# A change to a kernel

A Trainium2 kernel in Tile. Each change is traced through the code before it is run; then its result is given, and at the end why.

## The inputs

From the reference program:

~~~python
D_MODEL = 1024
BATCH = 1
SEQ = 256
DEPTH = 2
GRID_W = 64
CTX_LEN = 256
NORM_EPS = 1e-6
D_FF = 4 * D_MODEL
N_MOD = 6
SSD_HEADDIM = 64
SSD_HEADS = 16
SSD_INNER = SSD_HEADS * SSD_HEADDIM
SSD_GROUPS = 4
SSD_STATE = 128
SSD_CHUNK = 128
SSD_XBC = SSD_INNER + 2 * SSD_GROUPS * SSD_STATE
CONV_K = 3
GLA_HEADS = 8
GLA_DK = 64
GLA_DV = 128
GLA_KEY = GLA_HEADS * GLA_DK
GLA_VAL = GLA_HEADS * GLA_DV
GLA_GATE_RANK = 16
GLA_GATE_NORM = 16.0
HGRN_HEADS = 8
HGRN_DK = 128
HGRN_DV = 128
HGRN_WIDTH = HGRN_HEADS * HGRN_DV
S5_GROUP = 16
S5_GROUPS = 24
S5_WIDTH = S5_GROUPS * S5_GROUP
S5_STATE = 64
LIN_CHUNK = 64
EVEN_SPLITS = (SSD_INNER, SSD_XBC, 2 * SSD_HEADS, GLA_KEY, GLA_KEY, GLA_VAL, 2 * GLA_GATE_RANK, GLA_VAL)
ODD_SPLITS = (HGRN_WIDTH, HGRN_WIDTH, 2 * HGRN_WIDTH, HGRN_WIDTH, S5_WIDTH)
EVEN_IN = sum(EVEN_SPLITS)
ODD_IN = sum(ODD_SPLITS)
EVEN_MIX = SSD_INNER + GLA_VAL
ODD_MIX = HGRN_WIDTH + S5_WIDTH
kernel_name = 'hybrid_ssd_gla_hgrn2_s5_dit'
~~~

The reference program's inputs, by name, type and shape:

~~~text
x: float32 [1, 256, 1024]
c: float32 [1, 1024]
ctx: float32 [1, 256, 1024]
c_ctx: float32 [1024]
ada_w: float32 [2, 1024, 6144]
ada_b: float32 [2, 6144]
norm1_w: float32 [2, 1024]
norm2_w: float32 [2, 1024]
ssd_gla_w_in: float32 [1, 1024, 6208]
ssd_conv_w: float32 [1, 3, 3, 2048]
ssd_conv_b: float32 [1, 2048]
ssd_dt_bias: float32 [1, 2, 16]
ssd_a_log: float32 [1, 2, 16]
ssd_d: float32 [1, 16]
ssd_norm_w: float32 [1, 1024]
gla_gate_w: float32 [1, 2, 16, 512]
gla_gate_b: float32 [1, 2, 512]
gla_norm_w: float32 [1, 128]
ssd_gla_w_out: float32 [1, 2048, 1024]
hgrn_s5_w_in: float32 [1, 1024, 5504]
hgrn_lb_logits: float32 [2, 2, 1024]
hgrn_norm_w: float32 [1, 128]
s5_a_re: float32 [1, 2, 24, 64]
s5_a_im: float32 [1, 2, 24, 64]
s5_log_dt: float32 [1, 2, 24]
s5_b_re: float32 [1, 24, 64, 16]
s5_b_im: float32 [1, 24, 64, 16]
s5_c_re: float32 [1, 24, 16, 64]
s5_c_im: float32 [1, 24, 16, 64]
s5_d: float32 [1, 384]
s5_glu_w: float32 [1, 384, 384]
s5_glu_b: float32 [1, 384]
hgrn_s5_w_out: float32 [1, 1408, 1024]
mlp_w1: float32 [2, 1024, 4096]
mlp_w2: float32 [2, 4096, 1024]
final_norm_w: float32 [1024]
~~~

## The kernel

This version passes the check below. Parts that the changes do not touch are left out, as marked.

~~~python
import math
from contextlib import ExitStack
import numpy as np
import concourse.bass as bass
import concourse.tile as tile
from concourse import mybir
F32 = mybir.dt.float32
F32R = mybir.dt.float32r
I32 = mybir.dt.int32
AF = mybir.ActivationFunctionType
ALU = mybir.AluOpType
MUL, ADD, SUB, MIN, MAX = ALU.mult, ALU.add, ALU.subtract, ALU.min, ALU.max
PSUM = bass.MemoryType.PSUM
P = 128
T = 512
DM = 1024
EPS = 1e-6
RAW, HL = 4, 4
PD, PQ = 4, 4
QB, HB = 3, 12
EB, UB = 2, 2
S5R = 3
CB = 4
NALT = 100
NID = 8
DTM = 11
NF = 2
HACT = 2
ZN = 3, 1, 2, 2
ADN = 0, 6, 11, 0
WA = 0, 1
QP = -2, 1, 2, 5
VP = -2, -1, 0, -1
GP = -1, 0, 4, 6
SP = -2, -1, 1, 3, 3, 5
def emit(tc, A, out):
    nc = tc.nc
    V, S, G, PE, Q = nc.vector, nc.scalar, nc.gpsimd, nc.tensor, nc.sync
    top = ExitStack()
    def pool(name, bufs=1, side=None, stack=top, space=None):
        kw = dict(name=name, bufs=bufs, reuse_waits="tile")
        if side:
            kw["side"] = side
        if space is not None:
            kw["space"] = space
        return stack.enter_context(tc.tile_pool(**kw))
    cp = pool("const")
    hp = pool("acts")
    wp = pool("weights")
    pd = pool("psd", bufs=PD, space=PSUM)
    pq = pool("pss", bufs=PQ, space=PSUM)
    def tl(p, shape, tag, dt=F32, bufs=None):
        kw = dict(tag=tag, name=tag)
        if bufs is not None:
            kw["bufs"] = bufs
        return p.tile(list(shape), dt, **kw)
    def ps_d():
        return tl(pd, [P, T], "psd")
    def ps_s():
        return tl(pq, [P, T], "pss")
    def act(out_, in_, func, scale=1.0, bias=0.0):
        S.activation(out=out_, in_=in_, func=func, scale=scale, bias=bias)
    def tt(eng, o, a, b, op):
        eng.tensor_tensor(out=o, in0=a, in1=b, op=op)
    def ts(eng, o, a, s1, op0, s2=None, op1=None):
        if op1 is None:
            eng.tensor_scalar(out=o, in0=a, scalar1=s1, scalar2=None, op0=op0)
        else:
            eng.tensor_scalar(out=o, in0=a, scalar1=s1, scalar2=s2, op0=op0, op1=op1)
    def stt(eng, o, a, s, b, op0, op1):
        eng.scalar_tensor_tensor(out=o, in0=a, scalar=s, in1=b, op0=op0, op1=op1)
    def mm(o, l, r, start=True, stop=True):
        PE.matmul(o, lhsT=l, rhs=r, start=start, stop=stop, skip_group_check=True)
    def mm3(o, l, r, start, stop):
        mm(o, l[0], r[0], start, False)
        mm(o, l[0], r[1], False, False)
        mm(o, l[1], r[0], False, stop)
    def tr(o, i, rows=P):
        PE.transpose(o, i, ident[:rows, :rows])
# ... lines 80 to 85 left out
    def asel(o, i, op, fill, base=0, cm=-1, pat=1):
        G.affine_select(out=o, in_=i, pattern=[[pat, P]], compare_op=op, fill=fill, base=base,
                        channel_multiplier=cm)
# ... lines 89 to 96 left out
    def cumsum(o, x, d):
        n = x.shape[0]
        o, x = (t_ if d == 0 else t_[:, ::-1] for t_ in (o, x))
        V.tensor_tensor_scan(out=o, data0=rz[:n], data1=x, initial=0.0, op0=MUL, op1=ADD)
    def rows(ap, pat, **kw):
        return ap.rearrange(pat, **kw)
# ... lines 103 to 116 left out
    def row(dst, ap):
        G.dma_start(out=dst, in_=ap)
# ... lines 119 to 143 left out
    def small_t(src, dst, n):
        ps = ps_s()
        tr(ps[:, :n], src[:n], n)
        V.tensor_copy(dst[:, :n], ps[:, :n])
    def sigmoid_(buf):
        act(buf, buf, AF.Exp, scale=-1.0)
        act(buf, buf, AF.Ln, bias=1.0)
        act(buf, buf, AF.Exp, scale=-1.0)
# ... lines 152 to 158 left out
    def conv_w(tap, m):
        r = tap * 16 + m
        return vC[:, r:r + 1] if r < P else vB[:, 64 + r - P:65 + r - P]
    lo_eng = [V]
    lo_n = [0]
    def wtile(W, k0, kt, c0, n):
        raw = tl(wp, [P, kt, n], "wraw", bufs=RAW)
        Q.dma_start(out=raw, in_=W[k0 * P:(k0 + kt) * P, c0:c0 + n].rearrange("(k p) c -> p k c", p=P))
        return wsplit(raw, kt, n)
    def wsplit(raw, kt, n):
        hi = tl(wp, [P, kt, n], "whi", F32R, bufs=HL)
        lo = tl(wp, [P, kt, n], "wlo", F32R, bufs=HL)
        act(hi, raw, AF.Copy)
        eng = lo_eng[lo_n[0] % len(lo_eng)]
        lo_n[0] += 1
        tt(eng, lo, raw, hi, SUB)
        return hi, lo
    def ada_steps(l, g3, scratch):
        ps = ps_s()
        for k in range(8):
            for hf in range(2):
                raw = tl(wp, [P, 1024], "wraw", bufs=RAW)
                c0 = g3 * 2048 + 1024 * hf
                Q.dma_start(out=raw, in_=A["ada_w"][l, k * P:(k + 1) * P, c0:c0 + 1024])
                for g in range(2):
                    gg = 2 * hf + g
                    PE.matmul(ps[32 * gg:32 * gg + 32], lhsT=cs[:, k], rhs=raw[:, g * T:(g + 1) * T],
                              start=(k == 0), stop=(k == 7), skip_group_check=True,
                              tile_position=(0, 32 * gg))
            yield
        sb = scratch()
        act(sb, ps, AF.Copy)
        yield
        p2 = ps_s()
        for b in range(4):
            tr(p2[:, b * P:(b + 1) * P], sb[:, b * P:(b + 1) * P])
        src = p2.rearrange("p (b g r) -> p g b r", b=4, r=32)[:, :, :, 0:2]
        bias = vA[:, l * 48 + g3 * 16:l * 48 + g3 * 16 + 16].rearrange("p (g b) -> p g b", g=4)
        dst = mod[l][:, g3 * 16:g3 * 16 + 16].rearrange("p (g b) s -> p g b s", g=4)
# ... lines 198 to 200 left out
    def ada_all(scratch, *lg):
        for l, g3 in lg:
            yield from ada_steps(l, g3, scratch)
    def step(it, n=1):
        for _ in range(n):
            next(it, None)
    def drain(it):
        for _ in it:
            pass
    def mod_scale(o, l, which, ks):
        j = 8 if which == 1 else 32
        w = vA[:, 96 + 16 * (which - 1) + 8 * l:104 + 16 * (which - 1) + 8 * l]
        for s in range(2):
            stt(V, o[:, ks, s], mod[l][:, j:j + 8, s][:, ks], 1.0, w[:, ks], ADD, MUL)
    HALF = {1: slice(0, 256), 0: slice(256, 512)}
    def norm(pl, src, l, which, t0=0):
# ... lines 217 to 220 left out
        sh = mod[l][:, 0:8] if which == 1 else mod[l][:, 24:32]
        cut = lambda s: slice(HALF[s].start - t0, HALF[s].stop - t0)
        def stats(s, eng=None):
            ssq = ps_s()
            for k in range(8):
                sq = tl(pl, [P, 256], "nsa" if eng and k == 0 else "nsq", bufs=2)
                act(sq, src(k, cut(s)), AF.Square)
                if eng is None:
                    mm(ssq[:, :256], ones, sq, k == 0, k == 7)
                elif k == 0:
                    acc = sq
                else:
                    tt(eng, acc, acc, sq, ADD)
            if eng:
                mm(ssq[:, :256], ones, acc)
            r = rstd[s] = tl(pl, [P, 256], f"nrs{s}")
            act(r, ssq[:, :256], AF.Ln, scale=1.0 / DM, bias=eps)
            act(r, r, AF.Exp, scale=-0.5)
        def apply(s, ks=slice(0, 8)):
            if ks.start not in have:
                have.add(ks.start)
                mod_scale(scl, l, which, ks)
            a = cut(s)
            for k in range(ks.start, ks.stop):
                xh = tl(pl, [P, 256], "nxh", bufs=3)
                tt(V, xh, src(k, a), rstd[s], MUL)
                sc_, sh_ = scl[:, k, s:s + 1], sh[:, k, s:s + 1]
                act(hi[:, k, a], xh, AF.Identity, scale=sc_, bias=sh_)
                if k % NALT == 0:
                    act(xh, xh, AF.Identity, scale=sc_, bias=sh_)
                else:
                    ts(V, xh, xh, sc_, MUL, sh_, ADD)
                tt(V, lo[:, k, a], xh, hi[:, k, a], SUB)
        return (hi, lo), stats, apply
    def gemm_f(ps, w, xs, first=True, last=True):
        n_ = len(xs)
        for k, x in enumerate(xs):
            mm3(ps, (w[0][:, k], w[1][:, k]), x, first and k == 0, last and k == n_ - 1)
    def by_halves(jobs, mid=None):
        pss = [ps_d() for _ in jobs]
        for s in (1, 0):
            for ps, (w, xs, put) in zip(pss, jobs):
                gemm_f(ps[:, HALF[s]], w, xs(HALF[s]))
                put(s, ps)
            if s == 1 and mid:
                mid()
    def ktiles(x, a=slice(None)):
        return [(x[0][:, k, a], x[1][:, k, a]) for k in range(x[0].shape[1])]
    def gemm_t(W, c0, x, toks, put):
        w = [wtile(W, 4 * i, 4, c0, 256) for i in range(2)]
        for i, pair in enumerate(toks):
            ps = ps_d()
            for j, tok in enumerate(pair):
                t_ = slice(tok * P, (tok + 1) * P)
                for k in range(8):
                    wk = w[k // 4]
                    mm3(ps[:, 256 * j:256 * j + 256], (x[0][:, k, t_], x[1][:, k, t_]),
                        (wk[0][:, k % 4], wk[1][:, k % 4]), k == 0, k == 7)
            put(i, ps)
    xd = tc.dram_tile([8, P, T], F32, name="xd")
    xd2 = tc.dram_tile([8, P, 256], F32, name="xd2")
    acd = tc.dram_tile([2, 16, T], F32, name="acd")
    w1d = tc.dram_tile([2, 2, P, 12, P], F32, name="w1d")
    cld = tc.dram_tile([2, 2, P, 12, P], F32, name="cld")
    kcd = tc.dram_tile([384, 240], F32, name="kcd")
    phd = tc.dram_tile([3, P, 24, 64], F32, name="phd")
    def s5_setup(stack, side, eng):
        pl = pool("s5p", stack=stack, side=side)
        qb = ExitStack()
        plb = pool("s5ph", stack=qb, side=side)
        n_ = [0]
        def sm(shape=(P, 24)):
            n_[0] += 1
            return tl(pl, list(shape), f"v{n_[0]}")
        pr = sm((P, P))
        V.memset(pr, 0.0)
        S.dma_start(out=pr[0:24], in_=A["s5_a_re"][0].rearrange("d (a t) p -> (d a) (t p)", t=2))
        S.dma_start(out=pr[24:48], in_=A["s5_a_im"][0].rearrange("d (a t) p -> (d a) (t p)", t=2))
        ld = sm((24, 2, 1))
        S.dma_start(out=ld[:, :, 0], in_=A["s5_log_dt"][0].rearrange("d (a t) -> (d a) t", t=2))
        lr = sm((24, 2, 64))
        V.tensor_copy(lr, ld.to_broadcast([24, 2, 64]))
        bs = [sm((P, 12, 16)) for _ in range(2)]
        crow = [[sm((96, 2, 64)) for _ in range(2)] for _ in range(2)]
        for i, n_k in enumerate(("re", "im")):
            src = A["s5_b_" + n_k][0].rearrange("(a t) p c -> t p a c", t=2)
            for t2 in range(2):
                S.dma_start(out=bs[i][64 * t2:64 * t2 + 64], in_=src[t2])
            src = A["s5_c_" + n_k][0].rearrange("(a t) c p -> a c t p", t=2)
            for a in range(12):
                S.dma_start(out=crow[i][a // 6][16 * (a % 6):16 * (a % 6) + 16], in_=src[a])
        yield
        ps = ps_s()
# ... lines 314 to 317 left out
        are, aim, ldt = pv[:, 0:24], pv[:, 24:48], pv[:, 48:72]
        MAGIC = 12582912.0
        def rnd(o, x, c):
            ts(V, o, x, c, MUL)
            ts(V, o, o, MAGIC, ADD)
            ts(V, o, o, -MAGIC, ADD)
        def split(c, bits, n):
            r, parts = c, []
            for _ in range(n - 1):
                e_ = math.floor(math.log2(abs(r))) - bits + 1
                q_ = math.floor(r / 2.0 ** e_) * 2.0 ** e_
                parts.append(q_)
                r -= q_
            return parts + [r]
        def minus_k(r, k, parts):
            for c in parts:
                stt(V, r, k, -c, r, MUL, ADD)
        def vexp(o, x):
            k, r, q_ = sm(), sm(), sm()
            ki = tl(pl, [P, 24], f"vi{n_[0]}", I32)
            V.tensor_copy(r, x)
            ts(V, r, r, -87.0, MAX, 88.0, MIN)
            rnd(k, r, 1.0 / math.log(2.0))
            minus_k(r, k, split(math.log(2.0), 12, 3))
            ts(V, q_, r, 1.0 / 5040.0, MUL)
            for c in (720.0, 120.0, 24.0, 6.0, 2.0, 1.0):
                stt(V, q_, q_, 1.0 / c, r, ADD, MUL)
            ts(V, q_, q_, 1.0, ADD)
            ts(V, k, k, 127.0, ADD, 8388608.0, MUL)
            V.tensor_copy(ki, k)
            tt(V, o, q_, ki.bitcast(F32), MUL)
        delta, mag, x, cth, sth = sm(), sm(), sm(), sm(), sm()
        vexp(delta, ldt)
# ... lines 351 to 355 left out
        for mult in (4096.0, 1.0):
            rnd(k, x, 1.0 / (two_pi * mult))
            minus_k(x, k, [p_ * mult for p_ in split(two_pi, 11, 4)])
        ts(V, x, x, -math.pi, MAX, math.pi, MIN)
        ts(V, x, x, 0.5, MUL)
        tt(V, y2, x, x, MUL)
        f_ = math.factorial
        ts(V, s_, y2, 1.0 / f_(13), MUL)
        for n in (11, 9, 7, 5, 3):
            stt(V, s_, s_, (-1.0) ** ((n - 1) // 2) / f_(n), y2, ADD, MUL)
        stt(V, s_, s_, 1.0, x, ADD, MUL)
        ts(V, c_, y2, -1.0 / f_(14), MUL)
        for n in (12, 10, 8, 6, 4, 2):
            stt(V, c_, c_, (-1.0) ** (n // 2) / f_(n), y2, ADD, MUL)
        ts(V, c_, c_, 1.0, ADD)
        stt(V, sth, s_, 2.0, c_, MUL, MUL)
# ... lines 372 to 379 left out
        den, m1_, zr, zi, t_ = sm(), sm(), sm(), sm(), sm()
# ... lines 381 to 383 left out
        V.reciprocal(out=den, in_=den)
# ... lines 385 to 394 left out
        def cmul(orr, oi, ar, ai, br, bi, shape, nbi=None, eng=eng):
            n_e = int(np.prod(shape))
            names = " ".join(f"x{i}" for i in range(len(shape)))
            dims = {f"x{i}": v_ for i, v_ in enumerate(shape)}
            a_, b_ = (tl(plc, [P, 768], n)[:, :n_e].rearrange(f"p ({names}) -> p {names}", **dims) for n in ("cma", "cmb"))
            tt(eng, a_, ar, br, MUL)
            tt(eng, b_, ai, bi, MUL)
            tt(eng, orr, a_, b_, SUB)
            tt(eng, a_, ar, bi if nbi is None else nbi, MUL)
            tt(eng, b_, ai, br, MUL)
            tt(eng, oi, a_, b_, ADD if nbi is None else SUB)
        def pwr(i, j, n):
            cmul(pw[0][:, :, i + 1:i + 1 + n], pw[1][:, :, i + 1:i + 1 + n],
                 pw[0][:, :, 1:1 + n], pw[1][:, :, 1:1 + n],
                 pw[0][:, :, j:j + 1].to_broadcast([P, 24, n]), pw[1][:, :, j:j + 1].to_broadcast([P, 24, n]),
                 (24, n))
# ... lines 411 to 445 left out
        BB = [tl(pl, [P, 24, 16], f"BB{i}") for i in range(2)]
# ... lines 447 to 451 left out
        for _ in range(NID):
# ... lines 453 to 466 left out
        for d in range(2):
# ... lines 468 to 477 left out
            for a0 in range(0, 12, 4):
                sl = slice(a0, a0 + 4)
                Wt = [tl(pl, [P, 4, 8, 16], f"wt{i}") for i in range(2)]
                CL = [tl(pl, [P, 4, 9, 16], f"cl{i}") for i in range(2)]
# ... lines 482 to 511 left out
        G.dma_start(out=kcd.rearrange("(a p) x -> p a x", p=P), in_=kc.rearrange("p a j c -> p a (j c)"))
    def s5_run(pl, h, dst):
# ... lines 514 to 516 left out
        def put_u(f):
            def put(s, ps):
                a = HALF[s]
                if s == 0:
                    act(usb[:, f], ps[:, a], AF.Copy)
                V.tensor_copy(uj[:, f, :, a.start // 8:a.stop // 8], ps[:, a].rearrange("p (m j) -> p j m", j=8))
            return put
        by_halves([(wtile(W1i, 0, 8, 5120 + P * f, P), lambda a: ktiles(h, a), put_u(f)) for f in range(3)])
        ud = tc.dram_tile([384, 8, 64], F32, name="ud")
        U = tl(pl, [P, 24, 64], "U")
        S.dma_start(out=ud.rearrange("(a p) j m -> p a j m", p=P), in_=uj)
# ... lines 528 to 586 left out
        pss = [ps_s() for _ in range(2)]
        for t2 in range(2):
            TT = ring()
# ... lines 590 to 596 left out
        for d in range(2):
            for i in range(2):
                CL = ring()
# ... lines 600 to 620 left out
        S.dma_start(out=yj, in_=yd.rearrange("(a p) j m -> p a j m", p=P))
# ... lines 622 to 629 left out
        c0 = 2.0 * math.sqrt(2.0 / math.pi)
# ... lines 631 to 635 left out
        S.dma_start(out=gwt, in_=A["s5_glu_w"][0].rearrange("(k p) c -> p k c", p=P))
# ... lines 637 to 649 left out
        ps = ps_s()
# ... lines 651 to 656 left out
    W0 = A["ssd_gla_w_in"][0]
    W1i = A["hgrn_s5_w_in"][0]
# ... lines 659 to 662 left out
        ps = ps_s()
# ... lines 664 to 675 left out
        p2 = ps_s()
# ... lines 677 to 700 left out
    xtm = tl(xp, [P, 4, DM], "xtm")
    lay = ExitStack()
    l0 = pool("l0", stack=lay)
    vtm = tl(l0, [P, 4, DM], "vtm")
    sr = tl(l0, [P, 4, DM], "sr")
# ... lines 706 to 711 left out
    def dt_proj():
        raw = tl(wp, [P, 8, P], "wraw", bufs=RAW)
        V.memset(raw, 0.0)
        for i, c0 in enumerate((3072, 3088, 5152, 5168)):
            Q.dma_start(out=raw[:, :, 32 * i:32 * i + 16], in_=W0[:, c0:c0 + 16].rearrange("(k p) c -> p k c", p=P))
        w = wsplit(raw, 8, P)
        ps = ps_d()
        gemm_f(ps, w, ktiles(h))
        act(dlr, ps, AF.Copy)
# ... lines 721 to 749 left out
        sg = src
# ... lines 751 to 789 left out
        S.dma_start(out=acd[d], in_=ac[32 * d:32 * d + 16])
    dtm, acm, wts, eac, etot = (tl(s1, [P, 4, 64], n) for n in ("dtm", "acm", "wts", "eac", "etot"))
    ddt = tl(s1, [P, 4, 16], "ddt")
    ps = ps_s()
# ... lines 794 to 798 left out
    ps = ps_s()
# ... lines 800 to 816 left out
    def bcol(t, c, lo_, n, w):
        return t[:, c, lo_:lo_ + n].unsqueeze(2).to_broadcast([P, n, w])
    def state(d, c, prev):
        xw = tl(s2, [P, DM], "xw", bufs=1)
        tt(G, xw.rearrange("p (h d) -> p h d", h=16), xtm[:, c].rearrange("p (h d) -> p h d", h=16),
           bcol(wts, c, 32 * d, 16, 64), MUL)
        o = tl(s2, [P, DM], f"H{d}", bufs=2)
        for hf in range(2):
            ps = ps_s()
            for g in range(2):
                gg = 2 * hf + g
                mm(ps[:, 256 * g:256 * g + 256], btm[:, c, gg * P:(gg + 1) * P], xw[:, gg * 256:gg * 256 + 256])
            oh = o[:, hf * T:(hf + 1) * T]
            if prev is None:
                act(oh, ps, AF.Copy)
            else:
                tt(V, oh.rearrange("p (h d) -> p h d", h=8),
                   prev[:, hf * T:(hf + 1) * T].rearrange("p (h d) -> p h d", h=8),
                   bcol(etot, c, 32 * d + 8 * hf, 8, 64), MUL)
                tt(V, oh, oh, ps, ADD)
        return o
    def scan_out(c, hs):
# ... lines 839 to 841 left out
        Ssb = tl(s2, [P, 4, P], "Ssb", bufs=1)
        act(Ssb, S_ps.rearrange("p (g i) -> p g i", g=4), AF.Copy)
        sdt = tl(s2, [P, 4, P], "y", bufs=2)
        tt(G, sdt, Ssb, ident.unsqueeze(1).to_broadcast([P, 4, P]), MUL)
        sd = tl(s2, [P, 4, 1], "sd")
        V.tensor_reduce(out=sd, in_=sdt, axis=mybir.AxisListType.X, op=ADD)
# ... lines 848 to 851 left out
        for hf in range(2):
            yI = ps_s()
            for g in (2 * hf, 2 * hf + 1):
                R = []
# ... lines 856 to 858 left out
                X = tl(s2, [P, 4, P], "X")
                W_ = tl(s2, [P, 4, P], "W")
# ... lines 861 to 870 left out
                        act(X[:, h_], R[1][:, h_], AF.Identity, bias=nac[:, c, col:col + 1])
                    else:
                        ts(V, X[:, h_], R[1][:, h_], acm[:, c, 32 + col:33 + col], SUB)
                    stt(V, X[:, h_], R[0][:, h_], acm[:, c, col:col + 1], X[:, h_], SUB, MIN)
                act(X, X, AF.Exp)
                tt(V, X, X, W_, MUL)
                for h_ in range(4):
                    hh = 4 * g + h_
                    o_ = (g % 2) * 256 + h_ * 64
                    for q_ in (0, 64):
                        PE.matmul(yI[q_:q_ + 64, o_:o_ + 64], lhsT=X[:, h_, q_:q_ + 64], rhs=xtm[:, c, hh * 64:hh * 64 + 64], start=True, stop=True, skip_group_check=True, tile_position=(0, q_))
                yield
            xs = xtm[:, c, hf * T:(hf + 1) * T]
            xs3 = xs.rearrange("p (h d) -> p h d", h=8)
            tt(G, xs3, xs3, dsk[:, 8 * hf:8 * hf + 8].unsqueeze(2).to_broadcast([P, 8, 64]), MUL)
            tt(V, xs, xs, yI, ADD)
            for d in range(2):
                if hs[d] is None:
                    continue
                yX = ps_s()
                for g in range(2):
                    gg = 2 * hf + g
                    mm(yX[:, 256 * g:256 * g + 256], cT[:, gg, c * P:(c + 1) * P], hs[d][:, gg * 256:gg * 256 + 256])
                t1 = tl(s2, [P, T], "y", bufs=2)
                tt(V, t1.rearrange("p (h d) -> p h d", h=8), yX.rearrange("p (h d) -> p h d", h=8),
                   bcol(eac, c, 32 * d + 8 * hf, 8, 64), MUL)
                tt(G, xs, xs, t1, ADD)
    def silu_ps(pl, ps, tag, bufs):
        sg = tl(pl, [P, T], tag, bufs=bufs)
        ts(V, sg, ps, -44.0, MAX)
        sigmoid_(sg)
        tt(V, sg, sg, ps, MUL)
        return sg
    PAIRS = ((0, 1), (2, 3))
    def two(t):
        return t.rearrange("p (t c) -> p t c", t=2)
    scr = [lambda: tl(s2, [P, T], "y", bufs=2)]
    adn = [0]
    def counted(it):
        for _ in it:
            adn[0] += 1
            yield
    ad = counted(ada_all(lambda: scr[0](), (0, 1), (0, 2)))
    def v_r_proj():
        for ch in range(4):
            def put(i, ps, ch=ch):
                act(vtm[:, 2 * i:2 * i + 2, 256 * ch:256 * ch + 256], two(ps), AF.Copy)
            gemm_t(W0, 4128 + 256 * ch, h, PAIRS, put)
            yield
        for ch in range(4):
            def put(i, ps, ch=ch):
                sg = sr[:, 2 * i:2 * i + 2, 256 * ch:256 * ch + 256]
                ts(V, sg, two(ps), -44.0, MAX)
                sigmoid_(sg)
                tt(V, sg, sg, two(ps), MUL)
            gemm_t(W0, 5184 + 256 * ch, h, PAIRS, put)
            yield
    fill = v_r_proj()
    f1 = state(0, 0, None)
    b1 = state(1, 1, None)
    step(fill)
    def run_out(c, hs):
        for i, _ in enumerate(scan_out(c, hs)):
            if i % 2 == 1:
                step(fill)
    f2 = state(0, 1, f1)
    b2 = state(1, 0, b1)
    run_out(0, (None, b1))
    run_out(1, (f1, None))
    f3 = state(0, 2, f2)
    b3 = state(1, 3, b2)
    run_out(2, (f2, b3))
    run_out(3, (f3, b2))
    vr = fill
    s2s.close()
    ssd.close()
    def both(gens):
        out_, live = [None, None], [0, 1]
        while live:
            for d in list(live):
                try:
                    next(gens[d])
                except StopIteration as e_:
                    out_[d] = e_.value
                    live.remove(d)
        return out_
    def lin_elem(pl, d, gc, q_, k_, kscal, esc, o0, nm):
        no = 4 - o0
        n = no * P
        cumsum(gc, gc, d)
        yield
        g3 = gc.rearrange("p (c t) -> p c t", t=P)
        last, mid = (P - 1, 63) if d == 0 else (0, 64)
        v3 = lambda t, m=no: t[:, :m * P].rearrange("p (c t) -> p c t", t=P)
        ke = tl(pl, [P, T], "ke", bufs=EB)
        ns = 3 if d == 0 else 4
# ... lines 967 to 980 left out
        act(kt, gm, AF.Exp, scale=-esc)
        tt(V, qt, q_, qt, MUL)
        yield
        el, em = (tl(pl, [P, 4, 1], n_, bufs=2) for n_ in ("el", "em"))
        act(el, g3[:, :, last:last + 1], AF.Exp, scale=esc)
        act(em, g3[:, :, mid:mid + 1], AF.Exp, scale=esc)
        ps = ps_s()
        for i, c in enumerate((0, 1, 2) if d == 0 else (0, 1, 3)):
            tr(ps[:, i * P:(i + 1) * P], ke[:, c * P:(c + 1) * P])
        kd = tl(pl, [P, 384], nm + "kd", bufs=UB)
        act(kd, ps[:, :384], AF.Copy)
        yield
        kl = k_[:, o0 * P:]
# ... lines 994 to 999 left out
    def lin_states(pl, d, kd, el, em, vsl, nh, o0, nm):
# ... lines 1001 to 1003 left out
        for i in range(3):
            c, nx = seq[i], seq[i + 1]
            ps = ps_s()[:, i * P:(i + 1) * P]
            at = min(c, 2) * P
            for hh in range(nh):
                mm(ps[hh * dk:(hh + 1) * dk], kd[:, at + hh * dk:at + (hh + 1) * dk], vsl(c, hh))
            s_ = tl(pl, [P, P], "su", bufs=3)
            if prev is None:
                act(s_, ps, AF.Copy)
            else:
                stt(V, s_, prev, el[:, c], ps, MUL, ADD)
            prev = s_
            if nx >= o0:
                sts[nx] = tl(pl, [P, P], f"{nm}st{nx}", bufs=UB)
                act(sts[nx], s_, AF.Copy, scale=em[:, nx])
            yield
        return sts
    def att_pair(att, d, slots):
        for i, (r, kt, qt, c0) in enumerate(slots):
            o = i * P
            A_, B_ = slice(c0, c0 + 64), slice(c0 + 64, c0 + P)
            if d == 0:
                mm(att[0:64, o:o + P], kt[r, A_], qt[r, c0:c0 + P])
                mm(att[64:P, o + 64:o + P], kt[r, B_], qt[r, B_])
            else:
                mm(att[0:64, o:o + 64], kt[r, A_], qt[r, A_])
                mm(att[64:P, o:o + P], kt[r, B_], qt[r, c0:c0 + P])
    def masked(pm, d, att, n):
        a3 = att[:, :n * P].rearrange("p (s i) -> p s i", s=n)
        m = (mf if d == 0 else mb).bitcast(I32).unsqueeze(1)
        if d == 0:
            V.copy_predicated(pm[0:64], m[0:64].to_broadcast([64, n, P]), a3[0:64])
            V.copy_predicated(pm[64:P, :, 64:P], m[64:P, :, 64:P].to_broadcast([64, n, 64]), a3[64:P, :, 64:P])
        else:
            V.copy_predicated(pm[0:64, :, 0:64], m[0:64, :, 0:64].to_broadcast([64, n, 64]), a3[0:64, :, 0:64])
            V.copy_predicated(pm[64:P], m[64:P].to_broadcast([64, n, P]), a3[64:P])
    def new_masks(pl, n):
        pm = [tl(pl, [P, n, P], f"pm{d}") for d in range(2)]
        for d in range(2):
            G.memset(pm[d], 0.0)
        return pm
    def lin_out(pl, pm, units, o_dst):
        n = len(units)
        if n == 2:
            a_ = ps_s()
            att = [a_[:, d * 256:] for d in range(2)]
        else:
            att = [ps_s(), ps_s()]
        for d in range(2):
            att_pair(att[d], d, [u_[d] for u_ in units])
        for d in range(2):
            masked(pm[d], d, att[d], n)
        pa = tl(pl, [P, n, P], "pa", bufs=2)
        tt(G, pa, pm[0], pm[1], ADD)
        o = ps_s()
        for i, u_ in enumerate(units):
            os_ = o[:, i * P:(i + 1) * P]
            inter = [x_ for x_ in u_[3:] if x_ is not None]
            for j, (qd_, s_) in enumerate(inter):
                mm(os_, qd_, s_, j == 0, False)
            mm(os_, pa[:, i], u_[2], not inter, True)
        o_dst(o)
    def rstd_small(t_, n):
        act(t_, t_, AF.Ln, scale=1.0 / n, bias=eps)
        act(t_, t_, AF.Exp, scale=-0.5)
    gla = ExitStack()
    g1 = pool("gla", stack=gla)
    g2 = pool("gla2", bufs=1, stack=gla)
    gw = tl(g1, [P, T], "gw")
    for d in range(2):
        S.dma_start(out=gw[64 + 32 * d:80 + 32 * d], in_=A["gla_gate_w"][0, d])
    pmask = new_masks(g1, 4)
    ssq = tl(g1, [P, 4, 4], "ssqz")
    osq = tl(g1, [P, 4, 8], "osq")
    def z_proj():
        for g in range(4):
            def put(i, ps, g=g):
                sg = silu_ps(g2, ps, "sg", 1)
                ys = xtm[:, 2 * i:2 * i + 2, 256 * g:256 * g + 256]
                tt(G, ys, ys, two(sg), MUL)
                for j in range(2):
                    S.activation(out=sg[:, 256 * j:256 * j + 256], in_=ys[:, j], func=AF.Square,
                                 accum_out=ssq[:, 2 * i + j, g:g + 1])
            gemm_t(W0, 256 * g, h, PAIRS, put)
            yield
        rstd_small(ssq, 256)
        for c in range(4):
            y3 = xtm[:, c].rearrange("p (g f) -> p g f", g=4)
            tt(V, y3, y3, ssq[:, c].unsqueeze(2).to_broadcast([P, 4, 256]), MUL)
        yield
    def vr_z():
        yield from vr
        yield from z_proj()
    fill = vr_z()
    def gla_w(t_):
        return [wtile(W0, 0, 8, c0 + P * t_, P) for c0 in (3104, 3616)]
    def gla_in(t_, ws):
        qk = []
        for w, sc in zip(ws, (0.125, 1.0)):
            ps = ps_d()
            gemm_f(ps, w, ktiles(h))
            d_ = tl(g2, [P, T], "gq" if sc != 1.0 else "gk", bufs=QB)
            act(d_, ps, AF.Copy, scale=sc)
            qk.append(d_)
        def chain(d):
            ps = ps_s()
            b0 = 64 + 32 * d
            mm(ps, gw[b0:b0 + 16, t_ * P:(t_ + 1) * P], dlr[b0:b0 + 16])
            gb = vB[:, 24 + 4 * d + t_:25 + 4 * d + t_]
            e1 = tl(g2, [P, T], "ge1", bufs=2)
            act(e1, ps, AF.Abs, bias=gb)
            yield
            act(e1, e1, AF.Exp, scale=-1.0)
            yield
            act(e1, e1, AF.Ln, bias=1.0)
            lg = tl(g2, [P, T], "gc", bufs=2)
            ts(V, lg, ps, gb, ADD, 0.0, MIN)
            yield
            tt(V, lg, lg, e1, SUB)
            yield
            nm = f"g{d}"
            qt, kt, kd, el, em = yield from lin_elem(g2, d, lg, qk[0], qk[1], None, 1.0 / 16.0, 0, nm)
            sts = yield from lin_states(g2, d, kd, el, em, lambda c, hh: vtm[:, c, (2 * t_ + hh) * P:(2 * t_ + hh + 1) * P],
                                        2, 0, nm)
            return qt, kt, sts
        return both([chain(d) for d in range(2)])
    def gla_out(t_, el_):
        for hh in range(2):
            units = []
            r = slice(64 * hh, 64 * hh + 64)
            hd_ = 2 * t_ + hh
            hs_ = slice(hd_ * P, (hd_ + 1) * P)
            for c in range(4):
                cs_ = slice(c * P, (c + 1) * P)
                un = [(r, el_[0][1], el_[0][0], c * P), (r, el_[1][1], el_[1][0], c * P), vtm[:, c, hs_]]
                for d in range(2):
                    s_ = el_[d][2].get(c)
                    un.append(None if s_ is None else (el_[d][0][r, cs_], s_[r]))
                units.append(un)
            def put(o, hs_=hs_, hd_=hd_):
                o3 = o.rearrange("p (c f) -> p c f", c=4)
                ov = vtm[:, :, hs_]
                act(ov, o3, AF.Copy)
                sq = tl(g2, [P, 4, P], "pa", bufs=2)
                tt(G, sq, ov, ov, MUL)
                tt(G, ov, ov, sr[:, :, hs_], MUL)
                V.tensor_reduce(out=osq[:, :, hd_:hd_ + 1], in_=sq, axis=mybir.AxisListType.X, op=ADD)
                rstd_small(osq[:, :, hd_:hd_ + 1], 128)
                tt(V, ov, ov, osq[:, :, hd_:hd_ + 1].to_broadcast([P, 4, P]), MUL)
            lin_out(g2, pmask, units, put)
    scr[0] = lambda: tl(g2, [P, T], "ge1", bufs=2)
    lo_eng[:] = [V, V, G]
    cur = gla_in(0, gla_w(0))
    wn = gla_w(1)
    for t_ in range(4):
        step(fill, ZN[t_])
        nxt = gla_in(t_ + 1, wn) if t_ < 3 else None
        wn = gla_w(t_ + 2) if t_ < 2 else None
        step(ad, ADN[t_])
        if t_ == 3:
            drain(fill)
            step(ad, max(0, 10 - adn[0]))
        gla_out(t_, cur)
        cur = nxt
    gla.close()
    lo_eng[:] = [V]
    WO = A["ssd_gla_w_out"][0]
    mgs = ExitStack()
    mg = pool("mixg", stack=mgs, side="right")
    scr[0] = lambda: tl(mg, [P, T], "adasb")
    for part, src in enumerate((xtm, vtm)):
        if part == 0:
            mx = [tl(hp, [P, 8, T], n, F32R) for n in ("hhi", "hlo")]
        else:
            mx = [tl(mg, [P, 8, T], n, F32R) for n in ("mgh", "mgl")]
        for f in range(8):
# ... lines 1180 to 1182 left out
            nw = vB[:, 16 + f:17 + f] if part == 0 else vB[:, 96:97]
            act(mx[0][:, f], ps, AF.Copy, scale=nw)
            stt(V, mx[1][:, f], ps, nw, mx[0][:, f], MUL, SUB)
        if part == 0:
            xT = tl(xp, [P, 8, T], "xtm")
            S.dma_start(out=xT, in_=xd.rearrange("k p t -> p k t"))
        def add_out(m):
            def put(s, ps):
                a = HALF[s]
                stt(V, xT[:, m, a], ps[:, a], mod[0][:, 16 + m, s:s + 1], xT[:, m, a], MUL, ADD)
            return put
# ... lines 1194 to 1212 left out
    def relu2(pl, ps, n, sq_eng):
        r = tl(pl, [P, T], "mr", bufs=2)[:, :n]
        act(r, ps, AF.Relu)
        tt(sq_eng, r, r, r, MUL)
        hi, lo = (tl(pl, [P, n], t, F32R, bufs=HB) for t in ("hidh", "hidl"))
        act(hi, r, AF.Copy)
        tt(V, lo, r, hi, SUB)
        return hi, lo
    def mlp(pl, l, h, x, extra, mid):
        W1, W2 = A["mlp_w1"][l], A["mlp_w2"][l]
        hid = {}
        def up(k):
            w = wtile(W1, 0, 8, k * P, P)
            ps = ps_d()
            gemm_f(ps, w, ktiles(h))
            hid[k] = relu2(pl, ps, T, V)
            step(extra)
        def add_out(m):
            def put(s, ps):
                a = HALF[s]
                stt(V, x[:, m, a], ps[:, a], mod[l][:, 40 + m, s:s + 1], x[:, m, a], MUL, ADD)
            return put
        def keep(k):
            def put(s, ps):
                if s == 0:
                    hid[k] = relu2(pl, ps, T, V)
            return put
        by_halves([(wtile(W1, 0, 8, k * P, P), lambda a: ktiles(h, a), keep(k)) for k in range(4)])
        for k in range(4, 8):
            up(k)
        for q in range(4):
            hq = lambda a: [(hid[k][0][:, a], hid[k][1][:, a]) for k in range(8 * q, 8 * q + 8)]
            for k in range(8 * q + 8, min(8 * q + 12, 32)):
                up(k)
            for m in range(4 if q == 3 else 8):
                w = wtile(W2, 8 * q, 8, m * P, P)
                ps = ps_d()
                gemm_f(ps, w, hq(slice(0, T)))
                for s in (1, 0):
                    add_out(m)(s, ps)
                step(extra)
            for k in range(8 * q + 12, min(8 * q + 16, 32)):
                up(k)
        drain(extra)
        by_halves([(wtile(W2, 24, 8, m * P, P), hq, add_out(m)) for m in range(4, 8)], mid)
    ml = ExitStack()
    mp = pool("mlp", stack=ml)
    s5s = ExitStack()
    s5i = s5_setup(s5s, "right", G)
    def background():
        ad = ada_all(lambda: tl(mp, [P, T], "mr", bufs=2), (1, 0), (1, 1), (1, 2))
        for i in range(30):
            step(s5i)
            yield
            step(ad)
            yield
        for _ in s5i:
            yield
        s5s.close()
    np_ = ExitStack()
    def next_norm():
        n1 = pool("norm", stack=np_)
        r = norm(n1, lambda k, a: xT[:, k, a], 1, 1)
        nn.extend(r)
        r[1](1, G)
        r[2](1)
# ... lines 1279 to 1285 left out
    S.dma_start(out=xd2.rearrange("k p t -> p k t"), in_=xT[:, :, 256:])
    lx.close()
    lay = ExitStack()
    l1 = pool("l1", stack=lay)
    hl = (h[0][:, :, 256:], h[1][:, :, 256:])
    ym = [tl(l1, [P, 3, 256], n, F32R) for n in ("ymh", "yml")]
    vtm = tl(l1, [P, 4, DM], "vtm")
    qs = tl(l1, [P, 8, 256], "qs")
    sgl = tl(l1, [P, 2, DM], "sgl")
    sx = ExitStack()
    s5 = s5_run(pool("s5run", stack=sx, side="right"), h, ym)
    lo_eng[:] = [V]
    step(s5)
    hg = ExitStack()
    h1 = pool("hgrn", stack=hg)
    lg_ = vB[:, 32:64].rearrange("p (l r) -> p l r", l=2)
    lbm, lbs, lb, omlb = (tl(h1, [P, 16], n) for n in ("lbm", "lbs", "lb", "omlb"))
    lbe = tl(h1, [P, 2, 16], "lbe")
    tt(V, lbm, lg_[:, 0], lg_[:, 1], MAX)
    for l in range(2):
        tt(V, lbe[:, l], lg_[:, l], lbm, SUB)
    act(lbe, lbe, AF.Exp)
    tt(V, lbs, lbe[:, 0], lbe[:, 1], ADD)
    V.reciprocal(out=lbs, in_=lbs)
    for l in range(2):
        tt(V, lbe[:, l], lbe[:, l], lbs, MUL)
    tt(V, lb, lbe[:, 0], lbe[:, 1], ADD)
    tt(V, lb, lb, lbe[:, 0], SUB)
    ts(V, omlb, lb, -1.0, MUL, 1.0, ADD)
    osq = tl(h1, [P, 2, 8], "osq1")
    def q_proj(ch):
        ps = ps_d()
        for mi in range(2):
            w = wtile(W1i, 0, 8, 256 * ch + P * mi, P)
            gemm_f(ps[:, 256 * mi:256 * mi + 256], w, ktiles(hl))
        q_ = qs[:, 2 * ch:2 * ch + 2]
        ts(V, q_, two(ps), -44.0, MAX)
        sigmoid_(q_)
        tt(V, q_, q_, two(ps), MUL)
    def v_proj(ch):
        def put(i, ps):
            act(vtm[:, 2 * i:2 * i + 2, 256 * ch:256 * ch + 256], two(ps), AF.Copy)
        gemm_t(W1i, 1024 + 256 * ch, h, PAIRS, put)
    def g_proj(ch):
        def put(i, ps):
            g_ = sgl[:, :, 256 * ch:256 * ch + 256]
            ts(V, g_, two(ps), -44.0, MAX)
            sigmoid_(g_)
            tt(V, g_, g_, two(ps), MUL)
        gemm_t(W1i, 4096 + 256 * ch, h, ((2, 3),), put)
    def hgrn_in(hd_):
        def chain(d):
            r = 8 * d + hd_
            w = wtile(W1i, 0, 8, 2048 + P * r, P)
            ps = ps_d()
            gemm_f(ps, w, ktiles(h))
            E = tl(h2, [P, T], "hE", bufs=2)
            act(E, ps, AF.Exp, scale=-1.0)
            yield
            ts(V, E, E, 1.8e19, MIN)
            L = tl(h2, [P, T], "hL", bufs=2)
            yield
            act(L, E, AF.Ln, bias=1.0)
            yield
            act(L, L, AF.Exp, scale=-1.0)
            yield
            tt(V, E, E, L, MUL)
            act(L, L, AF.Ln, scale=omlb[:, r:r + 1], bias=lb[:, r:r + 1])
            yield
            nm = f"h{d}"
            qt, kt, kd, el, em = yield from lin_elem(h2, d, L, qs[:, hd_], E, omlb[:, r:r + 1], 1.0, 2, nm)
            hs_ = slice(hd_ * P, (hd_ + 1) * P)
            sts = yield from lin_states(h2, d, kd, el, em, lambda c, _: vtm[:, c, hs_], 1, 2, nm)
            return qt, kt, sts
        return both([chain(d) for d in range(2)])
    def hgrn_out(hd_, res):
        units = []
        hs_ = slice(hd_ * P, (hd_ + 1) * P)
        r = slice(0, P)
        f_, b_ = res
        for c in (2, 3):
            cs_ = slice((c - 2) * P, (c - 1) * P)
            units.append([(r, f_[1], f_[0], (c - 2) * P), (r, b_[1], b_[0], (c - 2) * P), vtm[:, c, hs_],
                          (f_[0][:, cs_], f_[2][c]), (b_[0][:, cs_], b_[2][c])])
        def put(o):
            sq = tl(h2, [P, 2, P], "pa", bufs=2)
            for c in range(2):
                S.activation(out=sq[:, c], in_=o[:, c * P:(c + 1) * P], func=AF.Square,
                             accum_out=osq[:, c, hd_:hd_ + 1])
            rstd_small(osq[:, :, hd_:hd_ + 1], 128)
            for c in range(2):
                stt(V, vtm[:, 2 + c, hs_], o[:, c * P:(c + 1) * P], osq[:, c, hd_:hd_ + 1], sgl[:, c, hs_], MUL, MUL)
        lin_out(h2, pmask, units, put)
    def projs(slot):
        for f_, at in ((q_proj, QP), (v_proj, VP), (g_proj, GP)):
            for ch in range(4):
                if at[ch] == slot:
                    f_(ch)
        for a_ in SP:
            if a_ == slot:
                step(s5)
    projs(-2)
    projs(-1)
    h2 = pool("hgrn2", bufs=1, stack=hg)
    pmask = new_masks(h2, 2)
    lo_eng[:] = [V, V, G]
    def y_out(b):
        w = wtile(WO, 8, 3, 256 * b, 256)
        for i in range(2):
            gemm_f(po[b][:, HALF[1 - i]], [w_[:, :, i * P:(i + 1) * P] for w_ in w], ktiles(ym), i == 0, False)
    cur = hgrn_in(0)
    WO = A["hgrn_s5_w_out"][0]
    for hd_ in range(8):
        projs(hd_)
        nxt = hgrn_in(hd_ + 1) if hd_ < 7 else None
        if hd_ == 7:
            drain(s5)
            po = [ps_d() for _ in range(4)]
            for b in range(4):
                y_out(b)
        hgrn_out(hd_, cur)
        cur = nxt
    hg.close()
    sx.close()
    lo_eng[:] = [V]
    xL = tl(pool("xl", side="right"), [P, 8, 256], "xL")
    S.dma_start(out=xL, in_=xd2.rearrange("k p t -> p k t"))
    mx = [tl(hp, [P, 8, T], n, F32R).rearrange("p k t -> p (k t)")[:, :8 * 256].rearrange("p (k t) -> p k t", t=256)
          for n in ("hhi", "hlo")]
    def head_out(f):
        ps = ps_s()
        for c in range(2):
            tr(ps[:, c * P:(c + 1) * P], vtm[:, 2 + c, f * P:(f + 1) * P])
        act(mx[0][:, f], ps[:, :256], AF.Copy, scale=vB[:, 97:98])
        stt(V, mx[1][:, f], ps[:, :256], vB[:, 97:98], mx[0][:, f], MUL, SUB)
    kx = ktiles(mx)
    for f in range(6):
        head_out(f)
    for m in range(8):
        w = wtile(WO, 0, 6, m * P, P)
        gemm_f(po[m // 2][:, HALF[1 - m % 2]], w, kx[:6], False, False)
    for f in range(6, 8):
        head_out(f)
    for b in range(2):
        w = wtile(WO, 6, 2, 512 * b, 512)
        for i in range(4):
            m = 4 * b + i
# ... lines 1433 to 1437 left out
    n1 = pool("norm", stack=np_)
    h, stats, apply = norm(n1, lambda k, a: xL[:, k, a], 1, 2, 256)
    stats(0)
    apply(0)
# ... lines 1442 to 1445 left out
    G.dma_start(out=fw, in_=A["final_norm_w"].partition_broadcast(P))
    W1, W2 = A["mlp_w1"][1], A["mlp_w2"][1]
    hh_, hl_ = (tl(mp, [P, 32, 256], n, F32R) for n in ("hh1", "hl1"))
    for k in range(32):
        w = wtile(W1, 0, 8, k * P, P)
        ps = ps_d()[:, :256]
        gemm_f(ps, w, ktiles(h, slice(0, 256)))
        r = tl(mp, [P, 256], "mr", bufs=2)
        act(r, ps, AF.Relu)
        tt(G, r, r, r, MUL)
        act(hh_[:, k], r, AF.Copy)
        tt(V, hl_[:, k], r, hh_[:, k], SUB)
    ssq = ps_s()
    xo = tl(mp, [P, 2, DM], "xo")
    acc = tl(mp, [P, 256], "acc")
    hk = ktiles((hh_, hl_))
    for m in range(8):
        ps = ps_d()[:, :256]
        for kq in range(4):
            w = wtile(W2, 8 * kq, 8, m * P, P)
            gemm_f(ps, w, hk[8 * kq:8 * kq + 8], kq == 0, kq == 3)
        stt(V, xL[:, m], ps, mod[1][:, 40 + m, 0:1], xL[:, m], MUL, ADD)
        sq = acc if m == 0 else tl(mp, [P, 256], "mr", bufs=2)
        act(sq, xL[:, m], AF.Square)
        p2 = ps_s()
        if m > 6:
            for c in range(2):
                for i, s_ in enumerate((acc, sq)):
                    mm(ssq[:, c:c + 1], s_[:, c * P:(c + 1) * P], ones[:, 0:1], i == 0, i == 1)
        elif m:
            tt(G, acc, acc, sq, ADD)
        for c in range(2):
            tr(p2[:, c * P:(c + 1) * P], xL[:, m, c * P:(c + 1) * P])
        ms_ = slice(m * P, (m + 1) * P)
        tt(V, xo[:, :, ms_], p2[:, :256].rearrange("p (c f) -> p c f", c=2),
           fw[:, ms_].unsqueeze(1).to_broadcast([P, 2, P]), MUL)
    rs = tl(mp, [P, 2], "rs")
# ... lines 1483 to 1485 left out
    for hf in range(2):
# ... lines 1487 to 1493 left out
_INS = ['x', 'c', 'ctx', 'c_ctx', 'ada_w', 'ada_b', 'norm1_w', 'norm2_w', 'ssd_gla_w_in', 'ssd_conv_w', 'ssd_conv_b',
# ... lines 1495 to 1497 left out
def kernel(**inputs):
# ... lines 1499 to 1502 left out
    for name in _INS:
        a = np.ascontiguousarray(inputs[name])
        arrays[f"in_{name}_dram"] = a
        A[name] = nc.dram_tensor(f"in_{name}_dram", a.shape, mybir.dt.from_np(a.dtype), kind="ExternalInput").ap()
    out = nc.dram_tensor("out_0_dram", (1, 256, DM), F32, kind="ExternalOutput").ap()
# ... lines 1508 to 1512 left out
~~~

## The check

Each version is built for the chip and then run in the instruction-level simulator with its race detector on. The run must end, and the outputs must be finite and agree with the reference within bounds. A version can fail by a data race, a semaphore race, a deadlock, NaN or inf, wrong values, a read of memory that it has not written, or a refusal by the build. The simulator fills memory that was never written with NaN and refuses most reads of bytes that still belong to an earlier tile. Tile gives a tile its slot at its first write; tiles of one tag take their slots in the order in which the code first writes them, while other ready work may be reordered; a deadlock over slots is found when the kernel is built.

## Change 1, to the kernel above

~~~diff
--- before.py
+++ after.py
@@ -30,8 +30,8 @@
 ADN = 0, 6, 11, 0
 WA = 0, 1
 QP = -2, 1, 2, 5
-VP = -2, -1, 0, -1
-GP = -1, 0, 4, 6
+VP = -2, -1, -1, 0
+GP = -1, 0, 3, 4
 SP = -2, -1, 1, 3, 3, 5
 def emit(tc, A, out):
     nc = tc.nc
@@ -267,16 +267,19 @@
     def ktiles(x, a=slice(None)):
         return [(x[0][:, k, a], x[1][:, k, a]) for k in range(x[0].shape[1])]
     def gemm_t(W, c0, x, toks, put):
-        w = [wtile(W, 4 * i, 4, c0, 256) for i in range(2)]
-        for i, pair in enumerate(toks):
-            ps = ps_d()
-            for j, tok in enumerate(pair):
+        pss = [ps_d() for _ in toks]
+        for hf in range(2):
+            w = [wtile(W, 4 * hf + 2 * i, 2, c0, T) for i in range(2)]
+            for i, tok in enumerate(toks):
                 t_ = slice(tok * P, (tok + 1) * P)
-                for k in range(8):
-                    wk = w[k // 4]
-                    mm3(ps[:, 256 * j:256 * j + 256], (x[0][:, k, t_], x[1][:, k, t_]),
-                        (wk[0][:, k % 4], wk[1][:, k % 4]), k == 0, k == 7)
-            put(i, ps)
+                for k in range(4):
+                    kk = 4 * hf + k
+                    mm3(pss[i], (x[0][:, kk, t_], x[1][:, kk, t_]),
+                        (w[k // 2][0][:, k % 2], w[k // 2][1][:, k % 2]), kk == 0, kk == 7)
+                if hf == 1:
+                    put(i, pss[i])
+        yield
+        yield
     xd = tc.dram_tile([8, P, T], F32, name="xd")
     xd2 = tc.dram_tile([8, P, 256], F32, name="xd2")
     acd = tc.dram_tile([2, 16, T], F32, name="acd")
@@ -901,9 +904,7 @@
         sigmoid_(sg)
         tt(V, sg, sg, ps, MUL)
         return sg
-    PAIRS = ((0, 1), (2, 3))
-    def two(t):
-        return t.rearrange("p (t c) -> p t c", t=2)
+    ALL = (0, 1, 2, 3)
     scr = [lambda: tl(s2, [P, T], "y", bufs=2)]
     adn = [0]
     def counted(it):
@@ -912,19 +913,16 @@
             yield
     ad = counted(ada_all(lambda: scr[0](), (0, 1), (0, 2)))
     def v_r_proj():
-        for ch in range(4):
+        for ch in range(2):
+            c5 = slice(T * ch, T * ch + T)
+            yield from gemm_t(W0, 4128 + T * ch, h, ALL, lambda i, ps: act(vtm[:, i, c5], ps, AF.Copy))
+        for ch in range(2):
             def put(i, ps, ch=ch):
-                act(vtm[:, 2 * i:2 * i + 2, 256 * ch:256 * ch + 256], two(ps), AF.Copy)
-            gemm_t(W0, 4128 + 256 * ch, h, PAIRS, put)
-            yield
-        for ch in range(4):
-            def put(i, ps, ch=ch):
-                sg = sr[:, 2 * i:2 * i + 2, 256 * ch:256 * ch + 256]
-                ts(V, sg, two(ps), -44.0, MAX)
+                sg = sr[:, i, T * ch:T * ch + T]
+                ts(V, sg, ps, -44.0, MAX)
                 sigmoid_(sg)
-                tt(V, sg, sg, two(ps), MUL)
-            gemm_t(W0, 5184 + 256 * ch, h, PAIRS, put)
-            yield
+                tt(V, sg, sg, ps, MUL)
+            yield from gemm_t(W0, 5184 + T * ch, h, ALL, put)
     fill = v_r_proj()
     f1 = state(0, 0, None)
     b1 = state(1, 1, None)
@@ -1076,16 +1074,15 @@
     ssq = tl(g1, [P, 4, 4], "ssqz")
     osq = tl(g1, [P, 4, 8], "osq")
     def z_proj():
-        for g in range(4):
-            def put(i, ps, g=g):
+        for ch in range(2):
+            def put(i, ps, ch=ch):
                 sg = silu_ps(g2, ps, "sg", 1)
-                ys = xtm[:, 2 * i:2 * i + 2, 256 * g:256 * g + 256]
-                tt(G, ys, ys, two(sg), MUL)
+                ys = xtm[:, i, T * ch:T * ch + T]
+                tt(G, ys, ys, sg, MUL)
                 for j in range(2):
-                    S.activation(out=sg[:, 256 * j:256 * j + 256], in_=ys[:, j], func=AF.Square,
-                                 accum_out=ssq[:, 2 * i + j, g:g + 1])
-            gemm_t(W0, 256 * g, h, PAIRS, put)
-            yield
+                    S.activation(out=sg[:, 256 * j:256 * j + 256], in_=ys[:, 256 * j:256 * j + 256], func=AF.Square,
+                                 accum_out=ssq[:, i, 2 * ch + j:2 * ch + j + 1])
+            yield from gemm_t(W0, T * ch, h, ALL, put)
         rstd_small(ssq, 256)
         for c in range(4):
             y3 = xtm[:, c].rearrange("p (g f) -> p g f", g=4)
@@ -1319,20 +1316,22 @@
             w = wtile(W1i, 0, 8, 256 * ch + P * mi, P)
             gemm_f(ps[:, 256 * mi:256 * mi + 256], w, ktiles(hl))
         q_ = qs[:, 2 * ch:2 * ch + 2]
-        ts(V, q_, two(ps), -44.0, MAX)
+        p2 = ps.rearrange("p (t c) -> p t c", t=2)
+        ts(V, q_, p2, -44.0, MAX)
         sigmoid_(q_)
-        tt(V, q_, q_, two(ps), MUL)
-    def v_proj(ch):
-        def put(i, ps):
-            act(vtm[:, 2 * i:2 * i + 2, 256 * ch:256 * ch + 256], two(ps), AF.Copy)
-        gemm_t(W1i, 1024 + 256 * ch, h, PAIRS, put)
-    def g_proj(ch):
-        def put(i, ps):
-            g_ = sgl[:, :, 256 * ch:256 * ch + 256]
-            ts(V, g_, two(ps), -44.0, MAX)
-            sigmoid_(g_)
-            tt(V, g_, g_, two(ps), MUL)
-        gemm_t(W1i, 4096 + 256 * ch, h, ((2, 3),), put)
+        tt(V, q_, q_, p2, MUL)
+    def v_proj():
+        for ch in range(2):
+            c5 = slice(T * ch, T * ch + T)
+            yield from gemm_t(W1i, 1024 + T * ch, h, ALL, lambda i, ps: act(vtm[:, i, c5], ps, AF.Copy))
+    def g_proj():
+        for ch in range(2):
+            def put(i, ps, ch=ch):
+                g_ = sgl[:, i, T * ch:T * ch + T]
+                ts(V, g_, ps, -44.0, MAX)
+                sigmoid_(g_)
+                tt(V, g_, g_, ps, MUL)
+            yield from gemm_t(W1i, 4096 + T * ch, h, (2, 3), put)
     def hgrn_in(hd_):
         def chain(d):
             r = 8 * d + hd_
@@ -1376,11 +1375,13 @@
             for c in range(2):
                 stt(V, vtm[:, 2 + c, hs_], o[:, c * P:(c + 1) * P], osq[:, c, hd_:hd_ + 1], sgl[:, c, hs_], MUL, MUL)
         lin_out(h2, pmask, units, put)
+    vg = v_proj(), g_proj()
     def projs(slot):
-        for f_, at in ((q_proj, QP), (v_proj, VP), (g_proj, GP)):
-            for ch in range(4):
-                if at[ch] == slot:
-                    f_(ch)
+        for ch in range(4):
+            if QP[ch] == slot:
+                q_proj(ch)
+        for it, at in zip(vg, (VP, GP)):
+            step(it, at.count(slot))
         for a_ in SP:
             if a_ == slot:
                 step(s5)
~~~

### Trace

1. Hunks in order.
- VP, GP: new slots, now step counts for two generators.
- `gemm_t`: becomes a generator; one `psd` tile [P, 512] per token tile, all taken up front; weights [P, 2, 512] in two halves (`wraw`, `whi`, `wlo`); `put` in half 1; two `yield`s at the end.
- `PAIRS`, `two` removed, `ALL` added.
- `v_r_proj`: two 512-wide calls each for `vtm` and `sr`.
- `z_proj`: two calls; `xtm`, `sg`, `ssq` indices.
- `q_proj`: `p2` replaces `two(ps)`; `v_proj`, `g_proj` become generators on `vtm`, `sgl`.
- `projs`: steps `vg` by `at.count(slot)`.

2. Generator timing. Both `yield`s follow the `hf` loop, so the first `next` of a call emits the whole gemm, the second emits nothing, the third starts the next call. Call n of a chain (from 0) is emitted at step 2n+1. No `psd` tile stays open across a yield.

3. Weights and indices. `wtile(W, 4 * hf + 2 * i, 2, c0, T)` loads k-tiles 0-1, 2-3 (hf 0) and 4-5, 6-7 (hf 1). For hf=1, k=3: kk=7, `w[1][:, 1]` is k-tile 4+2+1=7, matching `x[:, 7]`. For hf=0, k=1: `w[0][:, 1]` is k-tile 1. Each tile is 2×512×4 = 4096 bytes per partition, equal to the old 4×256×4, so the weight pool keeps its size. The moving operand is [128, 512] float32r and the output 512 fp32; the Trainium skill, "PSUM — Partial Sum Buffer", allows one matmul output of at most one 2 KiB bank, which this fills exactly.

4. Accumulation. Four groups are open between hf 0 and hf 1. Each has its own tile, and a PSUM tile is padded to a bank, so `start` at kk=0 of token 1 clears only its own bank's bits. Inside `mm3`, `start` goes on the first matmul and `stop` on the third of kk=7. Each `put(i, pss[i])` follows the last matmul of group i and reads its own bank.

5. Can the four `psd` tiles deadlock? `PD = 4`, and `ALL` can hold all four slots at once, since pss[0] is released only after its `put` in hf 1, and the hf 0 writes to pss[1..3] come before that in the code. The safe condition is that every earlier `psd` tile is releasable by instructions emitted before the call.
- Layer 0 scan: `state` uses `ps_s`, and the printed `scan_out` lines use `ps_s` for `yI` and `yX`. Lines 839-841 and 856-858 (`S_ps`, `R`) are left out. `S_ps` is copied to `Ssb` before any yield; `R` is read before the `yield`.
- `gla_in`: its `ps_d` tiles are copied by `act(d_, ps, ...)` immediately; the chains use `ps_s`.
- `hgrn_in`: `ps` is read only by `act(E, ps, AF.Exp ...)`, and `both` finishes before the next `projs`.
- `po = [ps_d() ...]` is taken at hd_=7; the last gemm call is earlier (step 9).
- `s5_run` is partly left out; its printed `by_halves` finishes its puts before returning, and its other printed PSUM tiles are `ps_s`.
No printed line holds a `psd` tile over a call.

6. Weight slots, `HL = 4`. A call takes four `whi`/`wlo` pairs. In the GLA loop `wn = gla_w(t_ + 2)` holds two slots until `gla_in` on the next trip, but `step(fill, ZN[t_])` comes first in that trip. Before trip 0, `wn = gla_w(1)` holds two. The call's hf 0 pairs take the two free slots; the hf 1 pairs need two more. Slots come from a free pool, and the hf 0 pairs are released after the 48 hf 0 matmuls, which need only `h` and the four banks. The hf 1 pairs then take those slots. Peak demand is 2+2 = 4, equal to `HL`. The splits of hf 1 (ScalarE, with VectorE or GpSimd) are emitted before any `put`, and for their `whi`/`wlo` slots they wait only on PE work of hf 0, so no cycle forms.

7. Layer 0 step counts. `step(fill)` once, then `scan_out` yields 4 times per chunk, and `i % 2 == 1` gives 2 steps, 8 over four chunks: 9 steps by the printed lines. Calls land at step 1 (v, columns 0-511), 3 (v, 512-1023), 5 and 7 (`sr`). Step 9 ends the generator. All of `vtm` and `sr` is written before `gla_in(0)`. Columns 4128..5151 and 5184..6207 match the old ranges. `c5` in the lambda is used within the same trip, so late binding is harmless.

8. `z_proj`. `yield from vr` ends at once. Trip 0, ZN=3: call ch0, empty, call ch1. Trip 1: empty. Trip 2: `rstd_small` and the scaling, then the end. `ssq[:, i, 2 * ch + j]` covers i 0..3 and groups 0..3; group 2ch+j is columns 512ch+256j, the layout of `y3` with g=4. All 16 entries are written before `rstd_small(ssq, 256)`. `sg` has one buffer, released by its own put: `tt(V, sg, sg, ps, MUL)` takes one PSUM input, and `tt(G, ys, ys, sg, MUL)` touches SBUF only. `silu_ps` now meets 512 columns of one token tile, still [P, T].

9. Layer 1 schedule. VP counts: slot -2: 1 (ch0), slot -1: 2 (empty, ch1), slot 0: 1 (empty). `vtm` is complete before `hgrn_in(0)`; ch1 is also emitted before `hgrn_out` first overwrites `vtm[:, 2 + c, hs_]`. GP counts: slot -1: ch0 (heads 0-3); slot 0: empty; slot 3: ch1 (heads 4-7); slot 4: empty. `hgrn_out(0)` reads `sgl[:, c, 0:128]`, written at slot -1; `hgrn_out(4)` reads columns 512-639, written at slot 3. With `toks = (2, 3)`, `i` is 0 and 1, matching `sgl` [P, 2, DM] and `vtm[:, 2 + c]`. The generators stop at a bare yield with nothing left to emit.

10. Order inside `projs` and names. q, v, g, then s5, as before. `q_proj` at -2, 1, 2, 5 writes heads 0-1, 2-3, 4-5, 6-7; `hgrn_in(2)` runs in trip 1 after `projs(1)`. `h` is looked up when the generators run, between the layer 1 norm and the final rebinding. `two` and `PAIRS` have no remaining printed use; the omitted ranges after their definition (967-1003, 1180-1212, 1279-1285, 1433 on) are not guessed at. The sums keep the same three products per k-tile, in the same order.

11. Weighing. No printed line gives a fault. The riskiest new access is the four `psd` banks and two held `gla_w` weight pairs during the `z_proj` calls: both pools are exactly full, closed by `PD, PQ = 4, 4`, `RAW, HL = 4, 4` and the release of the hf 0 pairs after their matmuls. The remaining risk is a slot deadlock from scheduling or from omitted lines. The forecast is a pass.

Verdict before the run: it passes the check (chance of passing: 80 in 100).

### Result

The version passed the check. It also gave the right result on a Trainium2 chip.

## Why change 1 passed

A near version deadlocked:

~~~text
DeadlockException: Deadlock detected!
Tile xtm_4271 (needed by I-4272, InstDMACopy from kernel.py::1184) is waiting for a slot of tag 'xtm' (without tag= or offset=, a tile's tag is its name) of pool 'x' (bufs=1); all of that tag's slots are held by xtm_533.
Tile psd_3127 (needed by I-3128, InstMatmult from kernel.py::73) is waiting for a slot of tag 'psd' (without tag= or offset=, a tile's tag is its name) of pool 'psd' (bufs=4); all of that tag's slots are held by psd_3063, psd_3064, psd_3065, psd_3066.
[cut]
~~~

From that version to this one:

~~~diff
--- before.py
+++ after.py
@@ -279,5 +279,6 @@
                 if hf == 1:
                     put(i, pss[i])
-            yield
+        yield
+        yield
     xd = tc.dram_tile([8, P, T], F32, name="xd")
     xd2 = tc.dram_tile([8, P, 256], F32, name="xd2")
~~~

The change most easily breaks on the `psd` tag. `gemm_t` takes `pss = [ps_d() for _ in toks]`, four tiles for `ALL`, and `PD = 4`, so the tag is full from the hf 0 matmuls until the `put` calls of hf 1. The rule comes from the code and the builder's slot rule: tiles of one tag are first written in code order, and `psd` has four slots, so a later `psd` tile gets no slot until one of the four is released.

The near version yields inside the `hf` loop, so a step can stop after hf 0 with four banks open. Each step is one half-call there. By the printed lines, 8 of the 9 scan steps emit the four calls of `v_r_proj` and the ninth only ends that generator. `ZN[0] = 3` then emits both halves of the first `z_proj` call and stops after hf 0 of the second. `gla_in(1, wn)` then calls `ps_d()`. Its matmul likely is I-3128, waiting for psd_3127, while psd_3063 to psd_3066 wait on hf 1 matmuls written after it. Those matmuls cannot be moved ahead: their weight pairs are first written after those of `gla_w(2)`, and `gla_w(1)` and `gla_w(2)` fill `HL = 4` until `gla_in` gets its `psd` tiles. The message does not name the caller. The `xtm_4271` wait is likely downstream, since the old `xtm` still has unfinished users. The deadlock is found at build, so no program exists.

This version puts both `yield`s after the loop. One step emits both halves and every `put`, and the second yield keeps the step counts.

The trace in hindsight. Step 2 decided it: both yields follow the `hf` loop, so no `psd` tile stays open across a step. Step 5 then checked the other `psd` holders. Steps 5, 7 and 10 rested partly on left-out lines (`scan_out`, `s5_run`, omitted uses of `two`), and step 6 rested on the free-pool slot rule. The pass settles the slot deadlock over `psd` and over `whi`/`wlo` at `HL = 4`, and shows no leftover name breaks the build. The chip run gave the right result.

To carry over. When a generator takes as many tiles of one tag as the tag has `bufs`, check that no `yield` falls between their first writes and their last reads. If one does, count the steps and see whether code emitted at that pause first-writes a tile of the same tag.
